# A change to a kernel

A Trainium2 kernel in raw Bass. Each change is traced through the code before it is run; then its result is given, and at the end why.

## The inputs

From the reference program:

~~~python
D_MODEL = 1024
BATCH = 1
SEQ = 512
DEPTH = 1
CHUNK = 64
N_LEFT_CHUNKS = 8
BAND = (N_LEFT_CHUNKS + 1) * CHUNK
A_HEADS = 8
A_HEAD_DIM = 64
A_WIDTH = A_HEADS * A_HEAD_DIM
REL_CLIP = 256
B_HEADS = 8
B_HEAD_DIM = 64
B_WIDTH = B_HEADS * B_HEAD_DIM
IDX_HEADS = 8
IDX_DIM = 32
TOPK_MAX = 256
Q_BLOCK = 128
ROPE_THETA = 500000.0
ROT_DIM_B = B_HEAD_DIM // 4
ROT_DIM_IDX = IDX_DIM // 4
EPS = 1e-6
NEG = -1e30
SPLIT_SIZES = (
    A_WIDTH, A_WIDTH, A_WIDTH, A_WIDTH,
    B_WIDTH, B_HEAD_DIM, B_HEAD_DIM, B_WIDTH,
    IDX_HEADS * IDX_DIM, IDX_DIM, IDX_HEADS,
    D_MODEL, D_MODEL,
)
IN_WIDTH = sum(SPLIT_SIZES)
DEPTH_2 = 2
N_MIXERS = 2
N_A_LAYERS = (DEPTH_2 + 1) // 2
N_B_LAYERS = DEPTH_2 // 2
HG_HEADS = 6
HG_KDIM = 128
HG_VDIM = 128
HG_CHUNK = 64
HG_F = HG_HEADS * HG_KDIM
HG_V = HG_HEADS * HG_VDIM
MLA_HEADS = 6
MLA_Q_LORA = 384
MLA_KV_LORA = 256
MLA_NOPE = 128
MLA_ROPE = 64
MLA_QK = MLA_NOPE + MLA_ROPE
MLA_VDIM = 128
ROPE_THETA_2 = 10000.0
MIX_W = 768
def setup_inputs(seed=0):
    out = dict(first_inputs(seed))
    for name, value in second_inputs(seed + 1).items():
        if name != "x":
            out[name + "_2"] = value
    return out
def setup_inputs(seed=0):
    import zlib
    import numpy as np
    out = dict(_drawn_inputs(seed))
    spreads = {}
    factors = {'norm_gain': 3.452,
     'b_merge': 8.0,
     'rel_bias': 5.569,
     'mix_norm_g_2': 3.402,
     'ffn_norm_g_2': 2.84,
     'mem_norm_g_2': 8.0,
     'mem_q_norm_g_2': 8.0,
     'mem_k_norm_g_2': 8.0,
     'conv_b_2': 2.913,
     'hg_lb_logits_2': 2.902,
     'hg_out_norm_g_2': 4.622,
     'mla_qa_norm_g_2': 8.0,
     'mla_kva_norm_g_2': 8.0,
     'mla_q_norm_g_2': 8.0,
     'mla_k_norm_g_2': 8.0}
    for name, (base, spread) in spreads.items():
        noise = np.random.default_rng([zlib.crc32(name.encode()), seed]).standard_normal(out[name].shape)
        drawn = base * np.exp(spread * noise) if base else spread * noise
        out[name] = __import__('jax').numpy.asarray(drawn.astype(out[name].dtype))
    for name, factor in factors.items():
        out[name] = (out[name] * factor).astype(out[name].dtype)
    return out
~~~

## The kernel

This version passes the check below. Parts that the changes do not touch are left out, as marked.

~~~python
import itertools
from contextlib import ExitStack
import numpy as np
import concourse.bass as bass
from concourse import mybir
F32 = mybir.dt.float32
F32R = mybir.dt.float32r
I32 = mybir.dt.int32
I8 = mybir.dt.int8
ALU = mybir.AluOpType
ACT = mybir.ActivationFunctionType
P = 128
# ... lines 13 to 15 left out
KD = D // P
# ... lines 17 to 27 left out
HG = 6
LEVELS = [64, 32, 16, 8, 4, 2, 1]
MLH = 6
FF = 22
RING = 4
SPLIT = 2
# ... lines 34 to 43 left out
class Job:
    def __init__(self, slabs, banks, kts, empties):
        self.slabs, self.banks, self.kts, self.empties = slabs, banks, kts, empties
        self.done = slabs[-1] + 1
    def bank(self, t=0):
        return PLACE[self.banks[t]]
def plan_stream():
    jobs, emptied, place, before, n, u, at_ = {}, [], [], [], 0, 0, 0
    count = {"act": 0, "dve": 0}
    latest = {}
    def add(name, nslab, nbank, kts, who, among=(0, 1, 2, 3)):
        nonlocal n, u, at_
        jobs[name] = Job(list(range(n, n + nslab)), list(range(u, u + nbank)), kts, who)
        n += nslab
        for _ in range(nbank):
            count[who] += 1
            emptied.append((who, count[who]))
            b = among[at_ % len(among)]
            at_ = at_ % len(among) + 1
            place.append(b)
            before.append(latest.get(b))
            latest[b] = u
            u += 1
# ... lines 67 to 89 left out
    for k in range(HG):
        add(f"hf{k}", 1, 1, KD, "act")
    for k in range(HG):
        add(f"hq{k}", 1, 1, KD, "act")
    for k in range(2):
        add(f"hv{k}", 4, NT, KD, "act")
# ... lines 96 to 102 stand in the diff
            add(f"wo{l}{k}", 1, 1, KD, "dve")
        for k in range(FF):
            add(f"ua{l}_{k}", 1, 1, KD, "dve")
            add(f"ub{l}_{k}", 1, 1, KD, "dve")
        for k in range(KD):
            add(f"dn{l}{k}", 3, 1, FF, "dve")
    ffn(0)
    assert at_ % 4 == 0
# ... lines 111 to 127 left out
    return jobs, emptied, place, before, n
JOBS, EMPTIED, PLACE, BEFORE, NSLAB = plan_stream()
NSLAB = -(-(NSLAB + SPLIT) // RING) * RING
# ... lines 131 to 133 left out
def plan_heads():
    plan, idx, groups = {}, 0, {}
    for group, names, parts, m, nt in (("mk", [f"mk{l}{k}" for l in range(2) for k in range(2)], 1, 2, MEM // P),
                                       ("qm0", ["qm00", "qm01"], 1, 2, NT), ("ho", [f"ho{h}" for h in range(HG)], 1, 1, NT),
# ... lines 138 to 148 left out
HEADS, GROUPS = plan_heads()
# ... lines 150 to 155 left out
def build(nc, stream, xt_in, memt_in, pars, convp, consts, rope_tabs, toep, masks8, resets, cz_in, pos_in, out):
    with ExitStack() as ctx:
# ... lines 158 to 163 left out
        def sem(name):
            return ctx.enter_context(nc.semaphore(name))
# ... lines 166 to 182 left out
        TMP = at("TMP", [P, 2, TOK], 110)
# ... lines 184 to 216 left out
        YH = at("YH", [P, KD, TOK], A0 + 0, F32R)
        YL = at("YL", [P, KD, TOK], A0 + 16, F32R)
        HB = at("HB", [P, HG, TOK], A0 + 0)
        HKQ = at("HKQ", [P, 2 * HG, TOK], A0 + 20)
        HK, HQ = HKQ[:, 0:HG, :], HKQ[:, HG:2 * HG, :]
        HV = at("HV", [P, NT, HG * P], A0 + 44)
        HGT = at("HGT", [P, HG, TOK], A0 + 56)
# ... lines 224 to 256 left out
        DBS = ctx.enter_context(nc.psum_tensor("DB", [P, 4, TOK], F32))
        SC = [bank(f"SC{i}") for i in range(2)]
        TB = bank("TB")
        OB = bank("OB")
        DB = [DBS[:, i, :] for i in range(4)] + [TB[:, :]]
# ... lines 262 to 272 left out
        def col(name, i=0):
            c = COLS[name][0] + i
            return PAR[:, c:c + 1]
        raw_in = [sem(f"raw_in{i}") for i in range(RING)]
# ... lines 277 to 279 left out
        act_emptied = sem("act_emptied")
# ... lines 281 to 317 left out
        o_out = sem("o_out")
# ... lines 319 to 322 left out
        hs_std = sem("hs_std")
        hs_done = sem("hs_done")
# ... lines 325 to 339 left out
        ang_done = sem("ang_done")
        sin_done = sem("sin_done")
        sin_neg = sem("sin_neg")
        dve_chain = sem("dve_chain")
        act_chain = sem("act_chain")
        arena_free = sem("arena_free")
# ... lines 346 to 356 stand in the diff
        GROUP0 = {"a": 0, "b": 4, "m0": 8, "l": 10, "m1": 16}
        def flipped(s):
            if s["kind"][0] == "m":
                return DB[1].rearrange("p (e w) -> p e w", e=2), PT[:, 0, :].rearrange("p (e w) -> p e w", e=2)
            return DBS[:, 0:2, 0:s["w"]], PT[:, :, 0:s["w"]]
        def steps_a():
            for p in range(4):
                for i in range(NT):
                    for e in range(2):
# ... lines 366 to 368 left out
                        yield dict(qk=[(QA[r, p, P * i:P * i + P], KA[r, p, 0:w])], w=w,
# ... lines 370 to 373 left out
        def steps_b():
            for p in range(4):
                for i in range(NT):
                    for e in range(2):
# ... lines 378 to 380 left out
                        yield dict(qk=[(QB[r, p, P * i:P * i + P], KBT[r, 0:w])], w=w,
# ... lines 382 to 385 left out
        def steps_m(l):
            q = QM if l == 0 else QM1
            for p in range(2):
                for i in range(NT):
                    for e in range(2):
                        r = slice(DH * e, DH * e + DH)
                        h = 2 * p + e
                        yield dict(qk=[(q[r, p, P * i:P * i + P], MKT[l][r, p, :])], w=MEM,
# ... lines 394 to 397 left out
        def steps_l():
            for j in range(0, MLH, 2):
                for i in range(NT):
                    for e in range(2):
                        h, r = j + e, HALF[e]
                        w = P * (i + 1)
                        yield dict(qk=[(QN[:, h, P * i:P * i + P], KN[:, h, 0:w]),
# ... lines 405 to 409 left out
        segments, g = {}, 0
        for name, it in (("ab", list(steps_a()) + list(steps_b())), ("m0", list(steps_m(0))),
                         ("l", list(steps_l())), ("m1", list(steps_m(1)))):
            for s in it:
                s["g"], s["group"] = g, GROUP0[s["kind"]] + s["grp"]
                s["score"] = SCORE[name][g % len(SCORE[name])]
                s["scored"] = g - g % 2 + 2 - len(SCORE[name])
                g += 1
            two, first_group = name in ("ab", "l"), it[0]["group"]
            for s in it:
                s["left"] = s["group"] - (two and s["group"] > first_group)
            segments[name] = list(zip(it[0::2], it[1::2]))
        block = ctx.enter_context(nc.Block())
        @block.sync
        def _(sp):
            for k in range(0, KD, 2):
                sp.dma_start(X[:, k, :], xt_in[k]).then_inc(x_in[k], 16)
            for j in range(RING):
# ... lines 428 to 432 left out
            with sp.Fori(1, NSLAB // RING) as it:
                for j in range(RING):
                    sp.wait_ge(lo_done, it * RING + (j - RING + 1))
                    sp.dma_start(RAW[:, j, :], stream[bass.ds(it * RING + j, 1)].rearrange("o p n -> (o p) n")
                                 ).then_inc(raw_in[j], 16)
            for m in range(KD):
                sp.wait_ge(dve_emptied, EMPTIED[JOBS[f"dn1{m}"].banks[0]][1])
# ... lines 440 to 442 left out
        def _(pool):
            def low(j, n):
                s = j % SPLIT
                pool.wait_ge(hi_done, n + 1)
                nc.gpsimd.tensor_tensor(WL[:, s, :], RAW[:, j, :], WH[:, s, :].bitcast(F32),
                                        ALU.subtract).then_inc(lo_done, 1)
            def lows(first, end):
                a, b = -(-first // RING), end // RING
                for n in range(first, a * RING):
                    low(n % RING, n)
                with pool.Fori(a, b) as it:
                    for j in range(RING):
                        low(j, it * RING + j)
                for n in range(b * RING, end):
                    low(n % RING, n)
# ... lines 458 to 464 stand in the diff
                for l in range(8):
                    e = SB[:, l % 2, :]
                    if l >= 2:
                        pool.wait_ge(lv_x, 9 * h + l - 1)
                    elif h:
                        pool.wait_ge(lv_x, 9 * h - 2 * (l == 0))
                    if l < 7:
                        m = LEVELS[l]
                        bv = b.rearrange("p (n s m) -> p n s m", s=2, m=m)
                        ev = e.rearrange("p (n s m) -> p n s m", s=2, m=m)
                        ref = bv[:, :, 0, m - 1:m].broadcast_to([P, TOK // (2 * m), m])
                        nc.gpsimd.tensor_tensor(ev[:, :, 1, :], bv[:, :, 1, :], ref, ALU.subtract)
                        nc.gpsimd.tensor_tensor(ev[:, :, 0, :], ref, bv[:, :, 0, :], ALU.subtract).then_inc(lv_e, 1)
                    else:
# ... lines 479 to 489 stand in the diff
            mm = nc.tensor.matmul
            def wait_empty(u):
                if BEFORE[u] is not None:
                    who, c = EMPTIED[BEFORE[u]]
                    pe.wait_ge(act_emptied if who == "act" else dve_emptied, c)
            def feature_job(*args, **kw):
                for _ in feature_tiles(*args, **kw):
                    pass
            def feature_tiles(name, hi, lo, n=TOK, xready=None, inputs=None):
                job = JOBS[name]
                u = job.banks[0]
                wait_empty(u)
                o = DB[job.bank()][:, 0:n]
                for k in range(job.kts):
                    sl = job.slabs[k // 8]
                    s, c = sl % SPLIT, slice(P * (k % 8), P * (k % 8) + P)
                    if k % 8 == 0:
                        pe.wait_ge(lo_done, sl + 1)
                    if xready is not None:
                        pe.wait_ge(xl_done, xready + k + 1)
                    if inputs is not None:
                        pe.wait_ge(*inputs(k))
                    mm(o, WH[:, s, c], hi(k), start=(k == 0), stop=False)
                    mm(o, WH[:, s, c], lo(k), start=False, stop=False)
                    last = mm(o, WL[:, s, c], hi(k), start=False, stop=(k == job.kts - 1))
                    if k % 8 == 7 or k == job.kts - 1:
                        last.then_inc(slab_used, 1)
                    yield
            def packed_job(name, operands):
                for _ in packed_tiles(name, operands):
                    pass
            def packed_tiles(name, operands):
                job = JOBS[name]
                sl = job.slabs[0]
                s = sl % SPLIT
                pe.wait_ge(lo_done, sl + 1)
                for a, (hi, lo) in enumerate(operands):
                    wait_empty(job.banks[a])
                    o = DB[job.bank(a)][:, :]
# ... lines 529 to 536 left out
                    yield
# ... lines 538 to 540 left out
            def token_tiles(name, hi, lo, n, tiles=NT, xready=None):
                job = JOBS[name]
                per = job.kts // len(job.slabs)
                for j, sl in enumerate(job.slabs):
                    pe.wait_ge(lo_done, sl + 1)
                    s = sl % SPLIT
                    for kk in range(per):
# ... lines 548 to 550 left out
                        for t in range(tiles):
                            if k == 0:
                                wait_empty(job.banks[t])
# ... lines 554 to 561 left out
            def xh(k):
                return XH[:, k, :]
            def xl(k):
# ... lines 565 to 576 left out
            def norm_sum(q, n=TOK):
                pe.wait_ge(acc_done, ACC[q] + (KD - 1 if q in SQB else 1))
                sum_cols(SC[0], PB[:, 0 if q in SQB else 2, 0:n], ONES[:, 0:1]).then_inc(ss_done, 1)
            def norm_spread(q, n=TOK):
                pe.wait_ge(rs_ready, q + 1)
                spread(SC[1], RS[:, 0:n]).then_inc(rs_spread, 1)
            def attention(seg, banks_read, beside=None, pieces=1):
                n = len(seg)
                for wait in banks_read:
                    pe.wait_ge(*wait)
                for k in range(n + 3):
                    if k < n:
                        pair = seg[k]
                        if pair[0]["scored"] > 0:
                            pe.wait_ge(bm_done, pair[0]["scored"])
                        for a in range(len(pair[0]["qk"])):
                            for s in pair:
                                last = mm(s["score"][:, 0:s["w"]], *s["qk"][a], start=(a == 0), stop=(a == len(s["qk"]) - 1))
                                if a == len(s["qk"]) - 1:
                                    last.then_inc(qk_done, 1)
                    for _ in range(pieces if beside is not None and k >= 2 else 0):
                        next(beside, None)
                    if k >= 3:
                        pair = seg[k - 3]
                        pe.wait_ge(pt_done, pair[0]["g"] // 2 + 1)
                        if pair[0]["first"] and pair[1]["left"]:
                            pe.wait_ge(o_out, pair[1]["left"])
                        nv = len(pair[0]["v"])
                        _, pt = flipped(pair[0])
                        for t in range(nv):
                            for e, s in enumerate(pair):
                                last = mm(s["o"], s["v"][t], pt[:, e, P * t:P * t + P], start=(t == 0), stop=(t == nv - 1))
                        last.then_inc(pv_done, 1)
                    if 2 <= k < n + 2:
                        pair = seg[k - 2]
                        if pair[0]["g"]:
                            pe.wait_ge(pt_done, pair[0]["g"] // 2)
                        tb, _ = flipped(pair[0])
                        for e, s in enumerate(pair):
                            pe.wait_ge(nrm_done, s["g"] + 1)
                            for t in range(s["w"] // P):
                                last = nc.tensor.transpose(tb[:, e, P * t:P * t + P], PROB[s["g"] % 4][:, P * t:P * t + P], IDENT)
                        last.then_inc(tr_done, 1)
# ... lines 620 to 624 left out
            def emptied(name):
                return act_emptied, EMPTIED[JOBS[name].banks[-1]][1]
# ... lines 627 to 641 left out
            def head_spread(name, bank_=None):
                q = HEADS[name][0]
                pe.wait_ge(hs_bc, q + 1)
                if q >= 2 and name[:2] != "ho":
                    pe.wait_ge(hs_done, q - 1)
# ... lines 647 to 649 left out
                spread(bank_ if bank_ is not None else (SC[1], OB)[q % 2], src[:, 0:n]).then_inc(hs_rb, 1)
# ... lines 651 to 655 left out
            pe.wait_ge(*emptied("vbiw"))
# ... lines 657 to 670 left out
            fill = ["qa2", "qa3", "ka0", "ka1", "ka2", "ka3"]
# ... lines 672 to 683 left out
            for g in ("qb", "ga", "gb"):
                for k in range(4):
                    feature_job(f"{g}{k}", xh, xl)
                    if g == "gb":
                        rotate(4 + k, ROTB, QB[:, k, :], emptied(f"qb{k}"))
            pe.wait_ge(roped, 8)
            pe.wait_ge(irelu_done, n)
            pe.wait_ge(*emptied("va"))
            attention(segments["ab"], [emptied("gb3")], itertools.chain(*(feature_tiles(f"za{k}", xh, xl) for k in range(KD))), 2)
            assert JOBS["zb0"].bank() != 3
            for k in range(KD):
                feature_job(f"zb{k}", xh, xl)
                if k == 0:
                    pe.wait_ge(o_out, 8)
# ... lines 698 to 722 left out
            for k in range(HG):
                feature_job(f"hf{k}", xh, xl, xready=XLB[3] if k == 0 else None)
                if k == 1:
                    for a in range(4):
                        head_sum("mk", a)
                if k == 2:
                    for a in range(4):
                        head_spread(f"mk{a // 2}{a % 2}")
            for k in range(HG):
# ... lines 732 to 738 stand in the diff
                for l in range(10):
                    if h == 1 and l in (0, 1):
                        head_sum("qm0", l)
                    elif h >= 2 and l == 2:
                        head_sum("ho", h - 2)
                    if n >= 2:
                        pe.wait_ge(lv_cp, n - 1)
                    o = SC[n % 2]
                    pe.wait_ge(lv_w, n + 1)
                    for t in range(NT):
# ... lines 749 to 752 left out
                        elif l == 7:
                            last = mm(o[:, c], HK[:, h, c], HQ[:, h, c], start=True, stop=True)
                    if l == 8:
                        for a, (j, i) in enumerate(((0, 1), (1, 2), (2, 3))):
                            mm(o[:, P * a:P * a + P], KX[:, P * j:P * j + P], QX[:, P * i:P * i + P], start=True, stop=True)
                        last = mm(o[:, 3 * P:4 * P], KX2[:, 0, :], QX[:, 2 * P:3 * P], start=True, stop=True)
                    if l == 9:
                        mm(o[:, 0:P], KX2[:, 1, :], QX[:, 3 * P:4 * P], start=True, stop=True)
                        last = mm(o[:, P:2 * P], KX2[:, 2, :], QX[:, 3 * P:4 * P], start=True, stop=True)
# ... lines 762 to 768 stand in the diff
                            next(job, None)
                pe.wait_ge(lv_cp, n)
                if h:
                    pe.wait_ge(ho_out, h)
                slot = {(0, 1): 0, (1, 2): 1, (2, 3): 2, (0, 2): 3, (1, 3): 4, (0, 3): 5}
                for i in range(NT):
                    for j in range(i + 1):
# ... lines 776 to 794 stand in the diff
                pe.drain().then_inc(arena_free, 1)
                norm_sum(ni)
                norm_spread(ni)
                ja = JOBS[f"ua{l}_0"]
                s0, u0 = ja.slabs[0], ja.banks[0]
                d0 = EMPTIED[BEFORE[u0]][1]
                with pe.Fori(0, FF // 2) as it:
                    for j in range(4):
                        pe.wait_ge(dve_emptied, it * 4 + (d0 + j))
                        pe.wait_ge(lo_done, it * 4 + (s0 + j + 1))
                        s = (s0 + j) % SPLIT
                        for k in range(KD):
                            c = slice(P * k, P * k + P)
                            o = DB[j][:, :]
                            if j == 0:
                                pe.wait_ge(xl_done, XLB[ni] + k + 1)
                            mm(o, WH[:, s, c], xh(k), start=(k == 0), stop=False)
                            mm(o, WH[:, s, c], xl(k), start=False, stop=False)
                            last = mm(o, WL[:, s, c], xh(k), start=False, stop=(k == KD - 1))
                        last.then_inc(slab_used, 1)
                jd = JOBS[f"dn{l}0"]
                s0, u0 = jd.slabs[0], jd.banks[0]
                d0 = EMPTIED[BEFORE[u0]][1]
                with pe.Fori(0, KD // 4) as it:
                    for j in range(4):
                        pe.wait_ge(dve_emptied, it * 4 + (d0 + j))
                        o = DB[j][:, :]
                        for k in range(FF):
                            sl = s0 + 3 * j + k // 8
                            s, c = sl % SPLIT, slice(P * (k % 8), P * (k % 8) + P)
                            if k % 8 == 0:
                                pe.wait_ge(lo_done, it * 12 + (sl + 1))
                            if j == 0:
                                pe.wait_ge(g_done, FF * l + k + 1)
                            mm(o, WH[:, s, c], GH[:, k, :], start=(k == 0), stop=False)
                            mm(o, WH[:, s, c], GL[:, k, :], start=False, stop=False)
                            last = mm(o, WL[:, s, c], GH[:, k, :], start=False, stop=(k == FF - 1))
                            if k % 8 == 7 or k == FF - 1:
# ... lines 833 to 839 stand in the diff
                feature_job(f"cq{k}", xh, xl, xready=XLB[5] if k == 0 else None)
            for k in range(2):
                feature_job(f"ckv{k}", xh, xl)
            feature_job("kpe", xh, xl)
            for k in range(3):
                head_sum("cq", 0, k)
            feature_job("qm10", xh, xl)
# ... lines 847 to 849 left out
            feature_job("qm11", xh, xl)
            head_spread("ckv")
            cq, ckv = (lambda j: CQH[:, j, :], lambda j: CQL[:, j, :]), (lambda j: CKH[:, j, :], lambda j: CKL[:, j, :])
            pe.wait_ge(hs_done, HEADS["cq"][0] + 1)
# ... lines 854 to 872 left out
            pe.wait_ge(hs_done, HEADS["ckv"][0] + 1)
            ukn0, ukn1 = packed_tiles("ukn0", [ckv] * 4), packed_tiles("ukn1", [ckv] * 2)
            uv0, uv1 = token_tiles("uv0", *ckv, 384), token_tiles("uv1", *ckv, 384)
            def turn(k):
                rotate(9 + k, ROTM, QR[:, k, :], (hs_done, HEADS[f"qn{2 * k + 1}"][0] + 1))
# ... lines 878 to 880 left out
            next(ukn0)
            head_sum("qn", 4, 1)
            for _ in ukn0:
                pass
            pe.wait_ge(hs_std, HEADS["qn5"][0] + 1)
            pe.wait_ge(kpe_sq, 1)
            sum_cols(SC[0][:, 72:76], PB[:, 2, :], BONES[:, 0:1]).then_inc(kpe_ss, 1)
# ... lines 888 to 911 left out
            pe.wait_ge(hs_done, HEADS["kn5"][0] + 1)
# ... lines 913 to 916 left out
        def _(act):
            A = nc.scalar.activation
            split_next = [0]
            def high(n, turn=0, turns=0):
                if n >= SPLIT:
                    act.wait_ge(slab_used, turn * turns + (n - SPLIT + 1))
                act.wait_ge(raw_in[n % RING], turn * (16 * turns // RING) + 16 * (n // RING + 1))
                A(WH[:, n % SPLIT, :], RAW[:, n % RING, :], ACT.Copy).then_inc(hi_done, 1)
# ... lines 925 to 928 left out
            def job_ready(name):
                split_past(name)
                act.wait_ge(slab_used, JOBS[name].done)
            def evac(name, dst, func=ACT.Copy, t=0, width=TOK, **kw):
                job_ready(name)
                A(dst, DB[JOBS[name].bank(t)][:, 0:width], func, **kw).then_inc(act_emptied, 1)
            def norm_squares(ni, src, ready, n=TOK, tiles=range(KD)):
                for k in tiles:
# ... lines 937 to 939 left out
                    A(SQ[:, k % 2, 0:n] if k else PB[:, 0, 0:n], src(k), ACT.Square).then_inc(sq_done, 1)
            def norm_std(ni, n=TOK):
# ... lines 942 to 944 left out
                A(NR[:, 0:n // P, 0], SC[0][:, 0:n // P], ACT.Sqrt, scale=1.0 / D, bias=col("eps")).then_inc(std_done, 1)
            def norm_high(ni, n=TOK, halves=None):
                for l, base in halves or ((0, XTB[ni]),):
                    for k in range(KD):
# ... lines 949 to 951 left out
                        A(XH[:, k, n * l:n * l + n], TMP[:, k % 2, 0:n], ACT.Copy).then_inc(xh_done, 1)
# ... lines 953 to 955 left out
            def head_square(idx, src, n=TOK):
# ... lines 957 to 962 left out
                A(square_at(idx)[:, 0:n], src, ACT.Square).then_inc(hs_sq, 1)
            def group_std(group, scale, eps):
                g, names, m, nt = GROUPS[group]
                act.wait_ge(hs_ss, HEADS[names[-1]][1][-1] + 1)
                if group == "kn":
                    act.wait_ge(kn_sum, 1)
                if g >= 2:
                    act.wait_ge(hs_bc, HEADS[list(GROUPS.values())[g - 1][1][0]][0])
                bank_, c = SUMS_AT[group]
                n = m * nt * len(names)
                A(HR[:, g % 2, 0:n, 0], HR[:, g % 2, 0:n, 0] if group == "kn" else bank_[:, c:c + n], ACT.Sqrt, scale=scale,
                  bias=col("eps", eps)).then_inc(hs_std, len(names))
            def attention(seg, after=None):
                n = len(seg)
                for k in range(n + 1):
                    if k < n:
                        for s in seg[k]:
                            g = s["g"]
                            act.wait_ge(bm_done, g + 1)
                            if g >= 4:
                                act.wait_ge(tr_done, g // 2 - 1)
                            A(PROB[g % 4][:, 0:s["w"]], SHIFT[g % 4][:, 0:s["w"]], ACT.Exp, scale=-1.0,
                              bias=ST[:, g % 4:g % 4 + 1], accum_out=ST[:, 8 + g % 4:9 + g % 4]).then_inc(exp_done, 1)
                            if after is not None:
                                after(s)
                    if k >= 1:
                        s = seg[k - 1][0]
                        act.wait_ge(tr_done, s["g"] // 2 + 1)
                        if s["g"]:
                            act.wait_ge(pv_done, s["g"] // 2)
                        tb, pt = flipped(s)
                        A(pt, tb, ACT.Copy).then_inc(pt_done, 1)
# ... lines 995 to 1005 left out
            A(LBC[:, 0:18], LBC[:, 0:18], ACT.Exp).then_inc(lb_e, 1)
            job_ready("vbiw")
            A(SQ[0:72, 1, :], DB[JOBS["vbiw"].bank()][0:72, :], ACT.Copy).then_inc(act_emptied, 1)
# ... lines 1009 to 1012 left out
            A(VB[:, :, :], turned[:, :, 0:DH], ACT.Copy).then_inc(vb_turned, 1)
# ... lines 1014 to 1019 left out
            for i in range(1, NT):
                w = P * (i + 1)
                for h in range(IDXH):
# ... lines 1023 to 1025 left out
                    A(RELU[n % 4][:, 0:w], LOGIT[n % 4][:, 0:w], ACT.Relu).then_inc(irelu_done, 1)
# ... lines 1027 to 1042 left out
            def next_bias(s):
                done, at_ = divmod(s["g"] // 2 - 5, 4)
# ... lines 1045 to 1050 left out
            act.wait_ge(act_emptied, EMPTIED[JOBS["za7"].banks[0]][1])
            for k in range(KD):
                A(ZA[:, k, :], ZA[:, k, :], ACT.Sigmoid).then_inc(za_gate, 1)
# ... lines 1054 to 1090 left out
            for k in range(HG):
                if k == 1:
                    for a in range(4):
                        act.wait_ge(act_emptied, EMPTIED[JOBS["mv1"].banks[1]][1])
                        head_square(HEADS[f"mk{a // 2}{a % 2}"][1][0], MKT[a // 2][:, a % 2, :], MEM)
                    group_std("mk", 1.0 / DH, 0)
                job_ready(f"hf{k}")
                b = DB[JOBS[f"hf{k}"].bank()]
                A(HB[:, k, :], b[:, :], ACT.Sigmoid)
                A(HK[:, k, :], b[:, :], ACT.Sigmoid, scale=-1.0).then_inc(act_emptied, 1)
            act.wait_ge(lb_done, 1)
            for k in range(HG):
                act.wait_ge(act_emptied, EMPTIED[JOBS[f"hf{k}"].banks[0]][1])
                A(HB[:, k, :], HB[:, k, :], ACT.Ln, scale=LBC[:, 30 + k:31 + k], bias=LBC[:, 24 + k:25 + k]).then_inc(hf_ln, 1)
            for k in range(HG):
                evac(f"hq{k}", HQ[:, k, :], ACT.Silu)
            for k in range(2):
                for t in range(NT):
                    evac(f"hv{k}", HV[:, t, 384 * k:384 * k + 384], t=t, width=384)
            sq0 = HEADS["qm00"][1][0]
            def head_out(h):
                act.wait_ge(ho_mm, h + 1)
                A(HQ[:, h, :], OB[:, :], ACT.Copy).then_inc(ho_out, 1)
                act.wait_ge(ho_out, h + 1)
                square(h + 2, HQ[:, h, :])
            def square(use, src):
                if use >= 2:
                    act.wait_ge(hs_ss, sq0 + use - 1)
                A(TMP[:, use % 2, :], src, ACT.Square).then_inc(hs_sq, 1)
            act.wait_ge(act_emptied, EMPTIED[JOBS["hv1"].banks[-1]][1])
            for h in range(HG):
                for l in range(7):
# ... lines 1123 to 1127 left out
                    A(EX[l % 2][:, :], SB[:, l % 2, :], ACT.Exp).then_inc(lv_x, 1)
# ... lines 1129 to 1131 left out
                A(SQ[:, h % 2, :], HB[:, h, :], ACT.Exp).then_inc(lv_x, 1)
                act.wait_ge(lv_w, 10 * h + 6)
                A(EX[1][:, :], SB[:, 1, :], ACT.Exp).then_inc(lv_x, 1)
                if h == 0:
                    for k in range(2):
                        evac(f"qm0{k}", QM[:, k, :])
                    act.wait_ge(act_emptied, EMPTIED[JOBS["qm01"].banks[0]][1])
# ... lines 1139 to 1157 stand in the diff
                ja = JOBS[f"ua{l}_0"]
                s0, u0, base = ja.slabs[0], ja.banks[0], FF * l
                with act.Fori(0, FF // 2) as it:
                    for jj in range(2):
                        act.wait_ge(cv_g, it * 2 + (base + 2 * l + jj + 1))
                        for e, dst in ((0, SB), (1, PB)):
                            j = 2 * jj + e
                            w = CW[:, l, bass.ds(it * 2 + jj, 1), :].rearrange("p o c -> p (o c)")
                            high(s0 + j + SPLIT, it, 4)
                            act.wait_ge(slab_used, it * 4 + (s0 + j + 1))
                            A(dst[:, jj, :], DB[j][:, :], ACT.Identity, scale=w[:, 4 * e + 2:4 * e + 3],
                              bias=w[:, 4 * e + 3:4 * e + 4]).then_inc(cv_i, 1)
                        act.wait_ge(dve_emptied, it * 4 + (EMPTIED[u0 + 2 * jj][1]))
                        A(PT[:, jj, :], SB[:, jj, :], ACT.Silu).then_inc(cv_s, 1)
                s0 = JOBS[f"dn{l}0"].slabs[0]
                with act.Fori(0, KD // 4) as it:
                    for j in range(12):
                        high(s0 + j + SPLIT, it, 12)
                split_next[0] = s0 + 3 * KD + SPLIT
# ... lines 1177 to 1180 left out
            for k in range(3):
                evac(f"cq{k}", CQ[:, k, :])
            for k in range(2):
                evac(f"ckv{k}", CKV[:, k, :])
            act.wait_ge(act_emptied, EMPTIED[JOBS["ckv1"].banks[0]][1])
            for k in range(3):
                head_square(HEADS["cq"][1][k], CQ[:, k, :])
            group_std("cq", 1.0 / 384, 0)
            evac("kpe", KPE[:, :])
            for k in range(2):
                head_square(HEADS["ckv"][1][k], CKV[:, k, :])
            evac("qm10", QM1[:, 0, :])
            group_std("ckv", 1.0 / 256, 0)
            evac("qm11", QM1[:, 1, :])
            act.wait_ge(act_emptied, EMPTIED[JOBS["qm11"].banks[0]][1])
            for k in range(2):
                head_square(HEADS[f"qm1{k}"][1][0], QM1[:, k, :])
            group_std("qm1", 1.0, 1)
            for k, t in enumerate((SINM, COSM)):
                act.wait_ge(ang_done, k + 1)
                A(t[:, :], PB[:, 2 * k, :], ACT.Sin).then_inc(sin_done, 1)
            act.wait_ge(sin_done, 2)
            def evacuated(name, t=0):
                act.wait_ge(act_emptied, EMPTIED[JOBS[name].banks[t]][1])
# ... lines 1205 to 1214 left out
            A(PB[:, 2, :], KPE[:, :], ACT.Square).then_inc(kpe_sq, 1)
# ... lines 1216 to 1234 left out
        def _(dve):
            V = nc.vector
            chain = [0]
            def link(ins):
                chain[0] += 1
                ins.then_inc(dve_chain, 1)
                dve.wait_ge(dve_chain, chain[0])
# ... lines 1242 to 1252 left out
            def norm(ni, srcs, halfway=None):
# ... lines 1254 to 1261 left out
                for a in range(len(srcs) + 1):
                    if a == KD and halfway is not None:
                        halfway()
                    if a < len(srcs):
                        src, gain, _ = srcs[a]
                        if base + a >= 2:
                            dve.wait_ge(xl_done, base + a - 1)
                        V.scalar_tensor_tensor(TMP[:, a % 2, 0:n], src, gain, SC[1][:, 0:n], ALU.mult, ALU.mult).then_inc(xt_done, 1)
                    if a:
                        src, _, (k, c) = srcs[a - 1]
                        dve.wait_ge(xh_done, base + a)
                        V.tensor_tensor(XL[:, k, c], TMP[:, (a - 1) % 2, 0:n], XH[:, k, c].bitcast(F32),
                                        ALU.subtract).then_inc(xl_done, 1)
# ... lines 1275 to 1283 left out
            def rope(r, x, cos, sin):
# ... lines 1285 to 1289 left out
                V.tensor_tensor(x, x, TMP[:, 0, :], ALU.add).then_inc(roped, 1)
            def add_to_x(name, k):
                j = JOBS[name]
                dve.wait_ge(slab_used, j.done)
                V.tensor_tensor(X[:, k, :], X[:, k, :], DB[j.bank()][:, :], ALU.add).then_inc(dve_emptied, 1)
                dve.wait_ge(dve_emptied, EMPTIED[j.banks[0]][1])
# ... lines 1296 to 1300 left out
            def group_roots(group):
                g, names, m, nt = GROUPS[group]
                dve.wait_ge(hs_std, HEADS[names[-1]][0] + 1)
# ... lines 1304 to 1322 left out
            def group_out(s):
# ... lines 1324 to 1335 left out
                V.tensor_tensor(lo[:, t, :], src, hi[:, t, :].bitcast(F32), ALU.subtract).then_inc(o_out, 1)
                if src is not s["bank"]:
                    dve.wait_ge(o_out, s["group"] + 1)
            def attention(seg, beside=None):
                n, leaving = len(seg), []
                def normalise(pair):
                    for s in pair:
                        g = s["g"]
                        dve.wait_ge(exp_done, g + 1)
                        V.reciprocal(ST[:, 16 + g % 4:17 + g % 4], ST[:, 8 + g % 4:9 + g % 4]).then_inc(sums_done, 1)
                    for s in pair:
                        g, p = s["g"], PROB[s["g"] % 4][:, 0:s["w"]]
                        dve.wait_ge(sums_done, g + 1)
                        V.tensor_scalar(p, p, ST[:, 16 + g % 4:17 + g % 4], None, ALU.mult).then_inc(nrm_done, 1)
                for k in range(n + 4):
                    for _ in range(4 if beside is not None and k >= 2 else 0):
                        next(beside, None)
                    if 2 <= k < n + 2:
                        normalise(seg[k - 2])
                    if k < n:
                        for s in seg[k]:
                            g = s["g"]
                            if s["kind"] == "a" and s["first"]:
                                dve.wait_ge(toep_in[s["grp"] % 2], 16 * (1 + s["grp"] // 2))
                            dve.wait_ge(qk_done, g + 1)
                            if g >= 4:
                                dve.wait_ge(exp_done, g - 3)
                            V.tensor_tensor_reduce(out=SHIFT[g % 4][:, 0:s["w"]], in0=s["score"][:, 0:s["w"]], in1=s["bias"],
                                                   scale=-1.0, scalar=3.0e38, op0=ALU.add, op1=ALU.min,
                                                   accum_out=ST[:, g % 4:g % 4 + 1]).then_inc(bm_done, 1)
                    if k >= 4:
                        leaving += [group_out(s) for s in seg[k - 4] if s["last"]]
                    while leaving and seg[0][0]["kind"][0] == "m" and next(leaving[0], "left") != "left":
                        pass
                    for _ in range(6 if seg[0][0]["kind"] == "l" else 2):
                        if leaving and next(leaving[0], "left") == "left":
                            leaving.pop(0)
                for group in leaving:
                    for _ in group:
                        pass
                dve.wait_ge(tr_done, seg[-1][0]["g"] // 2 + 1)
# ... lines 1377 to 1384 left out
            V.tensor_tensor(LBC[:, 12:18], lg[2], mx, ALU.subtract).then_inc(lb_e, 1)
# ... lines 1386 to 1425 left out
            dve.wait_ge(o_out, 8)
            for k in range(KD):
                j = JOBS[f"pab{k}"]
                dve.wait_ge(slab_used, j.done)
                dve.wait_ge(za_gate, k + 1)
                V.tensor_tensor(TMP[:, 0, :], DB[j.bank()][:, :], ZA[:, k, :], ALU.mult).then_inc(dve_emptied, 1)
                dve.wait_ge(act_emptied, EMPTIED[JOBS[f"zb{k}"].banks[0]][1])
                V.tensor_tensor(TMP[:, 1, :], DB[j.bank(1)][:, :], SQ[:, k % 2, :], ALU.mult).then_inc(dve_emptied, 1)
                dve.wait_ge(dve_emptied, EMPTIED[j.banks[1]][1])
# ... lines 1435 to 1445 left out
            for k in range(KD):
                V.scalar_tensor_tensor(X[:, k, :], X[:, k, :], col("final_gain", k), SC[1][:, :], ALU.mult, ALU.mult).then_inc(x_new, 1)
# ... lines 1448 to 1454 left out
            for l in range(2):
                for k in range(2):
# ... lines 1457 to 1459 left out
                    V.scalar_tensor_tensor(MKT[l][:, k, :], MKT[l][:, k, :], col(f"mk{l}"), r, ALU.mult, ALU.mult).then_inc(hs_done, 1)
# ... lines 1461 to 1469 left out
            dve.wait_ge(act_emptied, EMPTIED[JOBS["hq5"].banks[0]][1])
            def query_norm(k):
                r = EX[k][:, :]
                dve.wait_ge(hs_rb, HEADS[f"qm0{k}"][0] + 1)
                V.scalar_tensor_tensor(QM[:, k, :], QM[:, k, :], col("mq0"), r, ALU.mult, ALU.mult).then_inc(hs_done, 1)
            for h in range(HG):
# ... lines 1476 to 1502 left out
                def place(l):
# ... lines 1504 to 1511 left out
                    s = SC[n % 2]
# ... lines 1513 to 1524 left out
                        V.tensor_copy(AX[:, a:b_, :].rearrange("p t n -> p (t n)"), s[:, 0:P * (b_ - a)]).then_inc(lv_cp, 1)
                for t in range(10):
                    if 1 <= t <= 8:
                        weigh(t - 1)
                    if t >= 2:
                        place(t - 2)
# ... lines 1531 to 1537 stand in the diff
                    yield
# ... lines 1539 to 1556 stand in the diff
                dve.wait_ge(arena_free, {0: 3, 1: 6}[l])
                x_norm(ni, gain)
                ja = JOBS[f"ua{l}_0"]
                u0, base, c0 = ja.banks[0], FF * l, chain[0]
                d0 = EMPTIED[u0][1]
                V.drain().then_inc(cv_g, 2)
                with dve.Fori(0, FF // 2) as it:
                    for jj in range(2):
                        pair = it * 2 + (base + jj)
                        for e, dst in ((0, SB), (1, PB)):
                            j = 2 * jj + e
                            y, u = dst[:, jj, :], DB[j]
# ... lines 1569 to 1577 left out
                        V.tensor_tensor(TMP[:, jj, :], PT[:, jj, :], PB[:, jj, :], ALU.mult).then_inc(cv_g, 1)
# ... lines 1579 to 1581 left out
                        V.tensor_copy(gh, TMP[:, jj, :]).then_inc(dve_chain, 1)
                        dve.wait_ge(dve_chain, it * 6 + (c0 + 3 * jj + 3))
                        V.tensor_tensor(gl, TMP[:, jj, :], gh.bitcast(F32), ALU.subtract).then_inc(g_done, 1)
                chain[0] = c0 + 6 * (FF // 2)
                jd = JOBS[f"dn{l}0"]
                s0, u0, c1 = jd.slabs[0], jd.banks[0], chain[0] + 1
                link(V.memset(PB[:, 2, :], 0.0))
                with dve.Fori(0, KD // 4) as it:
                    for j in range(4):
                        dve.wait_ge(slab_used, it * 12 + (s0 + 3 * j + 3))
                        x = X[:, bass.ds(it * 4 + j, 1), :].rearrange("p o n -> p (o n)")
                        V.tensor_tensor(x, x, DB[j][:, :], ALU.add).then_inc(dve_emptied, 1)
                        if l == 0:
                            dve.wait_ge(dve_emptied, it * 4 + EMPTIED[u0 + j][1])
# ... lines 1596 to 1599 left out
                if l == 0:
                    chain[0] += 2 * KD
# ... lines 1602 to 1623 left out
            dve.wait_ge(hs_done, HEADS["cq"][0] + 1)
# ... lines 1625 to 1630 left out
            dve.wait_ge(hs_done, HEADS["ckv"][0] + 1)
            dve.wait_ge(act_emptied, EMPTIED[JOBS["kpe"].banks[0]][1])
            V.tensor_scalar(KPR[:, :], KPE[:, :], col("kn", 1), None, ALU.mult).then_inc(gain_done, 1)
# ... lines 1634 to 1636 left out
            for k in range(2):
                r = head_root(f"qm1{k}")
                V.scalar_tensor_tensor(QM1[:, k, :], QM1[:, k, :], col("mq1"), r, ALU.mult, ALU.mult).then_inc(hs_done, 1)
# ... lines 1640 to 1644 left out
            for h in range(MLH):
# ... lines 1646 to 1649 left out
                V.scalar_tensor_tensor(QR[half, h // 2, :], QR[half, h // 2, :], col("qn", 1)[half], r[half], ALU.mult,
                                       ALU.mult).then_inc(hs_done, 1)
                if h == 4:
                    dve.wait_ge(kpe_ss, 1)
                    dve.wait_ge(hs_ss, HEADS["kn5"][1][0] + 1)
# ... lines 1655 to 1664 left out
            for h in range(MLH):
# ... lines 1666 to 1669 left out
                V.tensor_tensor(KR[half, h // 2, :], KPR[half, :], r[half], ALU.mult).then_inc(hs_done, 1)
# ... lines 1671 to 1673 left out
def host_layout(inputs):
# ... lines 1675 to 1690 left out
    def token(name, w):
        t, slabs = tiles(w), JOBS[name].slabs
# ... lines 1693 to 1821 left out
~~~

## The check

Each version is built for the chip and then run in the instruction-level simulator with its race detector on. The run must end, and the outputs must be finite and agree with the reference within bounds. A version can fail by a data race, a semaphore race, a deadlock, NaN or inf, wrong values, a read of memory that it has not written, or a refusal by the build. The simulator fills memory that was never written with NaN and refuses most reads of bytes that still belong to an earlier tile.

## Change 1, to the kernel above

~~~diff
--- before.py
+++ after.py
@@ -96,7 +96,7 @@
     for k in range(2):
         add(f"qm0{k}", 1, 1, KD, "act", (0, 1))
     for k in range(HG):
-        add(f"hg{k}", 1, 1, KD, "act", (0, 1))
+        add(f"hg{k}", 1, 1, KD, "act", (0, 4))
     at_ = 0
     def ffn(l):
         for k in range(KD):
@@ -346,11 +346,12 @@
         gain_done = sem("gain_done")
         cv_g = sem("cv_g")
         hg_silu = sem("hg_silu")
+        yh_done = sem("yh_done")
         reset_ready = sem("reset_ready")
         out_done = sem("out_done")
         OUT2 = (OB, DB[3])
         EX = (DB[2], DB[3])
-        SCORE = {"ab": (SC[0], SC[1]), "m0": (SC[0], SC[1], TB, DB[0]),
+        SCORE = {"ab": (SC[0], SC[1]), "m0": (SC[0], SC[1]),
                  "l": (SC[0], SC[1], TB, DB[2]), "m1": (SC[0], SC[1], TB, DB[0])}
         SHIFT = (SB[:, 0, :], SB[:, 1, :], SQ[:, 0, :], SQ[:, 1, :])
         PROB = (PB[:, 0, :], PB[:, 1, :], PB[:, 2, :], RS[:, :])
@@ -458,7 +459,6 @@
             s0 = JOBS["qm00"].slabs[0]
             lows(0, JOBS["za7"].done + SPLIT)
             lows(JOBS["za7"].done + SPLIT, s0 + 2)
-            slabs = [[], [2, 3], [4, 5], [6], [7], [8]]
             pool.wait_ge(decays_ready, 1)
             for h in range(HG):
                 b = HB[:, h, :]
@@ -479,11 +479,10 @@
                         bv = b.rearrange("p (n m) -> p n m", m=P)
                         nc.gpsimd.tensor_tensor(e.rearrange("p (n m) -> p n m", m=P),
                                                 bv[:, :, P - 1:P].broadcast_to([P, NT, P]), bv, ALU.subtract).then_inc(lv_e, 1)
-                    if l == 1:
-                        for n in slabs[h]:
-                            low((s0 + n) % RING, s0 + n)
-            low((s0 + 9) % RING, s0 + 9)
-            lows(s0 + 10, JOBS["uv1"].done + SPLIT)
+                    if h == 1 and l == 1:
+                        low((s0 + 2) % RING, s0 + 2)
+                        low((s0 + 3) % RING, s0 + 3)
+            lows(s0 + 4, JOBS["uv1"].done + SPLIT)
             lows(JOBS["uv1"].done + SPLIT, NSLAB)
         @block.tensor
         def _(pe):
@@ -732,7 +731,6 @@
                 feature_job(f"hq{k}", xh, xl)
             for k in range(2):
                 token_job(f"hv{k}", xh, xl, 384)
-            fill = ["qm00", "qm01"] + [f"hg{k}" for k in range(HG)]
             n = 0
             pe.wait_ge(*emptied("hv1"))
             for h in range(HG):
@@ -762,7 +760,7 @@
                     last.then_inc(lv_mm, 1)
                     n += 1
                     if l == 0:
-                        beside = [feature_tiles(fill.pop(0), xh, xl) for _ in range(2 if h < 2 else 1)]
+                        beside = [feature_tiles(f"qm0{k}", xh, xl) for k in range(2 if h == 0 else 0)]
                     for job in beside if l < 8 else ():
                         next(job)
                         if l == 7:
@@ -776,19 +774,26 @@
                         a = PT[:, h % 2, P * i:P * i + P] if j == i else AX[:, slot[j, i], :]
                         last = mm(OB[:, P * i:P * i + P], HV[:, j, P * h:P * h + P], a, start=(j == 0), stop=(j == i))
                 last.then_inc(ho_mm, 1)
-            assert not fill
             def head_spreads():
                 for h in range(HG):
                     if h >= 2:
                         pe.wait_ge(hs_done, HEADS[f"ho{h - 2}"][0] + 1)
                     head_spread(f"ho{h}", DB[2 + h % 2])
                     yield
+            def gates_and_spreads():
+                gates = itertools.chain(*(feature_tiles(f"hg{k}", xh, xl) for k in range(HG)))
+                spreads = head_spreads()
+                for k in range(len(segments["m0"])):
+                    for _ in range(5):
+                        next(gates, None)
+                    next(spreads, None)
+                    yield
             for k in range(2):
                 head_spread(f"qm0{k}", EX[k])
             head_sum("ho", HG - 2)
             head_sum("ho", HG - 1)
             pe.wait_ge(hs_done, HEADS["qm01"][0] + 1)
-            attention(segments["m0"], [emptied("hg5"), (hs_std, HEADS["ho5"][0] + 1)], head_spreads())
+            attention(segments["m0"], [(hs_std, HEADS["ho5"][0] + 1)], gates_and_spreads())
             def tail(l, hi, lo, ni, inputs):
                 for k in range(KD):
                     feature_job(f"wo{l}{k}", hi, lo, inputs=inputs if k == 0 else None)
@@ -833,7 +838,7 @@
                                 last.then_inc(slab_used, 1)
                 pe.drain().then_inc(arena_free, 1)
             tail(0, lambda j: YH[:, j, :], lambda j: YL[:, j, :], 4,
-                 lambda j: (hs_done, HEADS["ho5"][0] + 1) if j < HG else (o_out, j + 3))
+                 lambda j: (yh_done, j + 1) if j < HG else (o_out, j + 3))
             norm_sum(5)
             norm_spread(5)
             for k in range(3):
@@ -1139,19 +1144,20 @@
                     for k in range(2):
                         square(k, QM[:, k, :])
                 else:
-                    for k in ((0, 1), (2,), (3,), (4,), (5,))[h - 1]:
-                        evac(f"hg{k}", HGT[:, k, :])
-                if h:
                     head_out(h - 1)
                 if h == 4:
-                    act.wait_ge(act_emptied, EMPTIED[JOBS["hg4"].banks[0]][1])
-                    A(HGT[:, 0:5, :], HGT[:, 0:5, :], ACT.Silu).then_inc(hg_silu, 1)
                     group_std("qm0", 1.0, 1)
             head_out(HG - 1)
-            act.wait_ge(act_emptied, EMPTIED[JOBS["hg5"].banks[0]][1])
-            A(HGT[:, 5, :], HGT[:, 5, :], ACT.Silu).then_inc(hg_silu, 1)
             group_std("ho", 1.0 / P, 0)
-            attention(segments["m0"])
+            def gate_out(s):
+                k = s["g"] // 2 - segments["m0"][0][0]["g"] // 2
+                for j in range(HG):
+                    if s["g"] % 2 and k == 2 + (8 * j + 7) // 5:
+                        evac(f"hg{j}", HGT[:, j, :])
+                if s["g"] % 2 and k == 3 + (8 * HG - 1) // 5:
+                    act.wait_ge(act_emptied, EMPTIED[JOBS["hg5"].banks[0]][1])
+                    A(HGT[:, :, :], HGT[:, :, :], ACT.Silu).then_inc(hg_silu, 1)
+            attention(segments["m0"], gate_out)
             def tail(l, ni):
                 split_past(f"wo{l}{KD - 1}")
                 norm_rest(ni)
@@ -1531,7 +1537,6 @@
                 place(8)
                 place(9)
             def head_outputs():
-                dve.wait_ge(hg_silu, 2)
                 group_roots("ho")
                 for h in range(HG):
                     head_copy("ho", h, HB[:, h, :])
@@ -1539,18 +1544,27 @@
                 for h in range(HG):
                     dve.wait_ge(hs_rb, HEADS[f"ho{h}"][0] + 1)
                     r = DB[2 + h % 2][:, :]
-                    link(V.scalar_tensor_tensor(TMP[:, 0, :], HQ[:, h, :], col("onorm"), r, ALU.mult, ALU.mult))
+                    V.scalar_tensor_tensor(HQ[:, h, :], HQ[:, h, :], col("onorm"), r, ALU.mult, ALU.mult).then_inc(hs_done, 1)
+                    for _ in range(4):
+                        yield
+                for _ in range(16):
                     yield
-                    link(V.tensor_tensor(TMP[:, 1, :], TMP[:, 0, :], HGT[:, h, :], ALU.mult))
+                dve.wait_ge(hg_silu, 1)
+                dve.wait_ge(hs_done, HEADS["ho5"][0] + 1)
+                for h in range(HG):
+                    link(V.tensor_tensor(TMP[:, 1, :], HQ[:, h, :], HGT[:, h, :], ALU.mult))
                     yield
                     link(V.tensor_copy(YH[:, h, :], TMP[:, 1, :]))
                     yield
-                    V.tensor_tensor(YL[:, h, :], TMP[:, 1, :], YH[:, h, :].bitcast(F32), ALU.subtract).then_inc(hs_done, 1)
-                    dve.wait_ge(hs_done, HEADS[f"ho{h}"][0] + 1)
+                    V.tensor_tensor(YL[:, h, :], TMP[:, 1, :], YH[:, h, :].bitcast(F32), ALU.subtract).then_inc(yh_done, 1)
+                    dve.wait_ge(yh_done, h + 1)
                     yield
             for k in range(2):
                 query_norm(k)
-            attention(segments["m0"], head_outputs())
+            outputs = head_outputs()
+            attention(segments["m0"], outputs)
+            for _ in outputs:
+                pass
             def tail(l, ni, gain):
                 for k in range(KD):
                     add_to_x(f"wo{l}{k}", k)
~~~

### Trace

1. Hunks in order.
   - Plan: the `hg` jobs move from banks (0, 1) to (0, 4). `DB[4]` is `TB`.
   - Semaphores and tables: `yh_done` is added; `SCORE["m0"]` shrinks to SC[0], SC[1].
   - Pool: the `slabs` table goes. Lows s0+2 and s0+3 run at h == 1, l == 1; the rest follow from s0+4.
   - PE head loop: `fill` goes, and only qm00 and qm01 run beside h == 0.
   - PE: `gates_and_spreads` is new, with five gate tiles and one spread per yield. The `emptied("hg5")` wait goes.
   - PE tail 0 waits on `yh_done`.
   - ACT: the hg evacuations and the Silu leave the head loop and move to `gate_out`, called from `attention`.
   - DVE: `head_outputs` scales HQ in place, yields, waits `hg_silu` 1, then makes YH/YL with `yh_done`. Leftovers are drained after attention.

2. Bank plan. `among[at_ % 2]` with `at_ = at_ % 2 + 1` alternates. If `at_` is even at qm00 the places are qm00 0, qm01 1, hg0 0, hg1 4, hg2 0, hg3 4, hg4 0, hg5 4; otherwise the hg order swaps. Is TB free when the first TB gate starts? Lines 262 to 272, where the sum banks are named, are left out. PE waits `(hs_std, HEADS["ho5"][0] + 1)` before attention, so the ho sums have been read by `group_std("ho")`; if they sit in TB, that wait closes it. m0 no longer scores in TB or DB[0], so gates and scores are disjoint.

3. DB[1] holds the m0 transposes (`flipped`), and qm01 used DB[1] or DB[0]. With the hg5 wait gone, who orders ACT's reads of qm00 and qm01 before PE's new writes? PE still waits `hs_done` for qm01. DVE's `query_norm` needs `hs_rb`, whose roots come from squares taken after `act.wait_ge(act_emptied, ...qm01...)`. That chain closes it.

4. Scores. ab has 32 + 32 = 64 steps, so m0 starts at g = 64. `scored = g - g % 2`: pair 64 waits `bm_done` 64, pair 66 waits 66, pair 78 waits 78. Each waits for the previous pair's SC reads. Segment l starts at 80 and waits only 78, while SC[0], SC[1] were read by g = 78, 79. Between them PE runs `norm_sum(4)`, which waits `acc_done`, raised by work behind DVE's attention. Closed.

5. Pool slabs. Low s0+2 needs `hi_done` s0+3, and `high(s0+2)` needs `slab_used` s0+1, which is qm00, done at h == 0. Low s0+3 needs qm01. Both are finished in the h == 0 trip, before pool needs lows at h == 1. Low s0+4 comes after the levels and needs hg0's `slab_used`. No cycle appears here.

6. Arena. HB occupies A0+0..12 KiB, HK 20..32, HQ 32..44, HV 44..56, HGT 56..68. YH is 0..16 and YL 16..32. HQ and HGT do not overlap YH or YL, so scaling HQ in place and reading it late is safe. `hs_done` for ho5 is waited before HQ is read.

7. Length of m0. `steps_m` loops p in range(2), i in range(NT), e in range(2). NT is 4: the `slot` dictionary covers only tile indices 0..3, and SEQ is 512 with P 128. That gives 16 steps, g = 64..79, and `zip(it[0::2], it[1::2])` gives 8 pairs.

8. Do 8 pairs issue all gates? `feature_tiles` yields once per k, `job.kts` = KD = 1024 // 128 = 8, so six jobs hold 48 tiles. `gates_and_spreads` loops `for k in range(len(segments["m0"]))`, 8 trips of `for _ in range(5)`:
   - first trip, tiles 0..4 of hg0;
   - second trip, tiles 5..9, which end hg0 and start hg1;
   - fifth trip, tiles 20..24, which end hg2;
   - eighth trip, tiles 35..39, which end hg4.

   PE's attention calls `next(beside, None)` with pieces = 1 for k = 2..10, nine calls. The ninth finds the loop over. Tiles 40..47, all of hg5, are never emitted, and nothing after attention drains the generator on PE. The spreads do get 8 calls, enough for 6.

9. Does ACT agree? `k = s["g"] // 2 - 32` takes 0..7. Evacuation of hg j occurs at `2 + (8 * j + 7) // 5`: j = 0 at 3, j = 1 at 5, j = 2 at 6, j = 3 at 8, j = 4 at 9, j = 5 at 11. The Silu is at 3 + 47 // 5 = 12. Only hg0, hg1 and hg2 are evacuated; k never reaches 8, 9, 11 or 12. The formula assumes more pairs than the segment has. ACT code after `attention(segments["m0"], gate_out)` goes straight to `def tail`, and the diff shows no later evac or Silu.

10. Could another line emit them? `hg_silu` is incremented only inside `gate_out` at k == 12, and both old increments are deleted. No left-out ACT region lies between the attention and tail that the hunk shows.

11. Consequences. DVE runs `head_outputs`, in attention or in `for _ in outputs`, to `dve.wait_ge(hg_silu, 1)`. The value stays 0, so DVE stops for ever. PE finishes or stalls in its attention and reaches tail 0, where wo00 needs the bank's earlier occupant emptied (an hg job that ACT never counts) and `yh_done` 1, which DVE raises only behind its stopped wait. ACT then waits for `slab_used` of the missing hg5 slab or for later norm work. Every queue stalls.

12. Is an earlier failure visible? Until that point the gates in flight are ordered: hg2 waits hg0's evacuation (ACT k = 3), hg3 waits hg1 (k = 5), hg4 waits hg2 (k = 6). Spread h waits `hs_done` of h−2 on DB[2 + h % 2], and HQ scaling waits `hs_rb`. Nothing unordered appears before the stop, and a never-incremented semaphore is no illegal operand for the build.

13. Forecast: the run hangs on every schedule. The decisive fact is that 8 trips times 5 is 40 tiles against 48, together with a Silu tied to a pair index of 12 in a segment of indices 0..7. The TB reuse is the only residual doubt for a race, and the `hs_std` wait covers it.

Verdict before the run: it deadlocks (chance of passing: 2 in 100).

### Result

The version deadlocked.

~~~text
DeadlockException: Deadlock detected!
simulate(): machine quiescent with 6 timeline(s) still parked — deadlock:
  Core 0: ACT waits for PE, PE waits for ACT.
  The program has branches, so an instruction said to be still to come may never run.
  Core 0: ACT is stuck at I-8024 (EventSemaphore, just before kernel.py:929): slab_used (Sem106) is 96 and must be >= 97. PE I-4366 (Matmult, kernel.py:513) would add 1, but comes 24 instructions after I-4335, where PE is stuck; 64 more instructions would add to it.
  Core 0: PE is stuck at I-4335 (EventSemaphore, just before kernel.py:511): act_emptied (Sem107) is 78 and must be >= 80. ACT I-8284 (Activation, kernel.py:939) would add 1, but comes 117 instructions after I-8024, where ACT is stuck; 30 more instructions would add to it.
  Core 0: DVE is stuck at I-10684 (EventSemaphore, just before kernel.py:1555): hg_silu (Sem183) is 0 and must be >= 1. Nothing found on this core adds to it.
  Core 0: SP is stuck at I-11931 (FusedRegOps, just before kernel.py:437): lo_done (Sem105) is 98 and must be >= 99. PL I-437 (TensorTensor, kernel.py:448) adds 1 on each pass of its loop, and PL is stuck in that loop at I-445; 7 more instructions would add to it.
  Core 0: PL is stuck at I-445 (TensorTensor, kernel.py:448): hi_done (Sem104) is 98 and must be >= 99. ACT I-8025 (Activation, kernel.py:929) would add 1, but comes 1 instruction after I-8024, where ACT is stuck; 65 more instructions would add to it.
~~~

## Trying a fix

Steps 8 to 11 found it: `hg_silu` stays 0 because only `gate_out` raises it, and the unissued `hg5` leaves `slab_used` at 96. Repair: issue all 48 tiles in eight trips, and place the last two evacuations and Silu after ACT's attention.

~~~diff
--- before.py
+++ after.py
@@ -785,5 +785,5 @@
                 spreads = head_spreads()
                 for k in range(len(segments["m0"])):
-                    for _ in range(5):
+                    for _ in range(6):
                         next(gates, None)
                     next(spreads, None)
@@ -1152,11 +1152,12 @@
             def gate_out(s):
                 k = s["g"] // 2 - segments["m0"][0][0]["g"] // 2
-                for j in range(HG):
-                    if s["g"] % 2 and k == 2 + (8 * j + 7) // 5:
+                for j in range(HG - 2):
+                    if s["g"] % 2 and k == 2 + (8 * j + 7) // 6:
                         evac(f"hg{j}", HGT[:, j, :])
-                if s["g"] % 2 and k == 3 + (8 * HG - 1) // 5:
-                    act.wait_ge(act_emptied, EMPTIED[JOBS["hg5"].banks[0]][1])
-                    A(HGT[:, :, :], HGT[:, :, :], ACT.Silu).then_inc(hg_silu, 1)
             attention(segments["m0"], gate_out)
+            for j in range(HG - 2, HG):
+                evac(f"hg{j}", HGT[:, j, :])
+            act.wait_ge(act_emptied, EMPTIED[JOBS["hg5"].banks[0]][1])
+            A(HGT[:, :, :], HGT[:, :, :], ACT.Silu).then_inc(hg_silu, 1)
             def tail(l, ni):
                 split_past(f"wo{l}{KD - 1}")
~~~

Six tiles in each of eight trips give 48. ACT empties `hg0` to `hg3` at k = 3, 4, 5, 7, before PE starts `hg2` to `hg5` at k = 4, 6, 7, 8. DVE makes 40 generator calls in attention against 46 yields before its `hg_silu` wait, so that wait falls after attention. The remaining risk is left-out code: a later use of TB, or arena bytes shared with the now later HGT writes. Chance of passing: 85 in 100.

The patched version passed the check.

The run confirms that the patch cures the fault; the patched version was not run on a chip. Gates still issue beside the m0 attention, through TB. It gives up the evacuations of `hg4` and `hg5` and the Silu inside ACT's attention. Draining `gates` on PE after attention, with ACT's late triggers moved out likewise, would be another place. Both hunks were tested only together, so neither is proven alone.

## Why change 1 failed

The rule comes from the code: a generator left unexhausted emits nothing more, and an equality on a pair index that the segment never reaches never fires. Before the change, each gate job was drawn for its eight tiles inside a head's trip, `assert not fill` checked that none was left, and ACT's evacuations and Silus stood in the head loop, at trips that it reaches, or right after it.

A chip would hang too, by the code: no instruction raises `hg_silu`. The Trainium skill's "Debugging Trainium Hangs" lists unsatisfiable waits as a cause.

The trace in hindsight. The forecast rests on the real cause, decided by steps 8 and 9. Step 11 foretold where DVE, PE and ACT stop, which agrees with the message.

Step 2 rested on left-out lines for where the sums lie, and step 4 on left-out lines for what raises `acc_done`. The failing run does not settle either past its stop. The patched version leaves the TB placement and the two-bank m0 scores as they are, and it passes the check.

To carry over. When jobs move into a generator fed from another loop, multiply its trips by the tiles per trip and compare with the job total. Evaluate each consumer's trigger index against the loop's last index, and check that leftovers are drained on every engine.
